# A change to a kernel

A Trainium2 kernel in raw Bass. Each change is traced through the code before it is run; then its result is given, and at the end why.

## The inputs

From the reference program:

~~~python
D_MODEL = 1024
BATCH = 1
SEQ = 512
DEPTH = 1
DEC_BATCH = 8
DEC_SEQ = 16
PAST_LEN = 256
CHUNK = 64
N_META = 16
META_CHUNK = -1
Q_BLOCK = 128
D_CONV = D_MODEL
CONV_W = 3
N_HEADS = 8
D_QK = 64
D_V = 2 * D_QK
D_ATTN = N_HEADS * D_V
PROJ_SIZES = (D_CONV, D_CONV, D_CONV, N_HEADS * 2 * D_QK, N_HEADS * 2 * D_QK, D_ATTN, D_MODEL, D_MODEL)
PROJ_SPLITS = (D_CONV, 2 * D_CONV, 3 * D_CONV, 3 * D_CONV + N_HEADS * 2 * D_QK, 3 * D_CONV + N_HEADS * 4 * D_QK, 3 * D_CONV + N_HEADS * 4 * D_QK + D_ATTN, 3 * D_CONV + N_HEADS * 4 * D_QK + D_ATTN + D_MODEL)
D_PROJ = 3 * D_CONV + N_HEADS * 4 * D_QK + D_ATTN + 2 * D_MODEL
N_GROUPS = 4
EXP_PER_GROUP = 8
N_EXPERTS = N_GROUPS * EXP_PER_GROUP
TOP_K_INNER = 2
D_EXPERT = D_MODEL // 4
ALPHA = (2.0 * DEPTH) ** 0.25
BETA = (8.0 * DEPTH) ** -0.25
LN_EPS = 1e-5
RMS_EPS = 1e-5
kernel_name = 'hybrid_conv_diffattn_hmoe_stream_step'
_drawn_inputs = setup_inputs
def setup_inputs(seed: int = 0) -> dict:
    key = jax.random.key(seed)
    ks = jax.random.split(key, 24)
    nrm = jax.random.normal
    f32 = jnp.float32
    return {
        'x_prompt': nrm(ks[0], (BATCH, SEQ, D_MODEL), f32),
        'x_sample': nrm(ks[1], (DEC_BATCH, DEC_SEQ, D_MODEL), f32),
        'cache_k': nrm(ks[2], (DEPTH, DEC_BATCH, N_META + PAST_LEN, N_HEADS, 2 * D_QK), f32),
        'cache_v': nrm(ks[3], (DEPTH, DEC_BATCH, N_META + PAST_LEN, N_HEADS, D_V), f32),
        'state_conv': nrm(ks[4], (DEPTH, DEC_BATCH, CONV_W - 1, D_CONV), f32),
        'meta_tokens': nrm(ks[5], (N_META, D_MODEL), f32),
        'w_in': nrm(ks[6], (DEPTH, D_MODEL, D_PROJ), f32) * D_MODEL ** -0.5,
        'conv_w': nrm(ks[7], (DEPTH, CONV_W, D_CONV), f32) * CONV_W ** -0.5,
        'lambda_qk': nrm(ks[8], (DEPTH, 4, D_QK), f32) * 0.1,
        'subln_g': 1.0 + 0.02 * nrm(ks[9], (DEPTH, D_V), f32),
        'w_branch': nrm(ks[10], (DEPTH, 2, D_CONV, D_MODEL), f32) * D_CONV ** -0.5,
        'w_out': nrm(ks[11], (DEPTH, D_MODEL, D_MODEL), f32) * (D_MODEL ** -0.5 * BETA),
        'ln1_g': 1.0 + 0.02 * nrm(ks[12], (DEPTH, D_MODEL), f32),
        'ln1_b': 0.02 * nrm(ks[13], (DEPTH, D_MODEL), f32),
        'w_group': nrm(ks[14], (DEPTH, D_MODEL, N_GROUPS), f32) * D_MODEL ** -0.5,
        'b_group': 0.01 * nrm(ks[15], (DEPTH, N_GROUPS), f32),
        'w_router': nrm(ks[16], (DEPTH, D_MODEL, N_EXPERTS), f32) * D_MODEL ** -0.5,
        'b_router': 0.01 * nrm(ks[17], (DEPTH, N_EXPERTS), f32),
        'w_gate_up': nrm(ks[18], (DEPTH, N_EXPERTS, D_MODEL, 2 * D_EXPERT), f32) * D_MODEL ** -0.5,
        'w_down': nrm(ks[19], (DEPTH, N_EXPERTS, D_EXPERT, D_MODEL), f32) * (D_EXPERT ** -0.5 * BETA),
        'ln2_g': 1.0 + 0.02 * nrm(ks[20], (DEPTH, D_MODEL), f32),
        'ln2_b': 0.02 * nrm(ks[21], (DEPTH, D_MODEL), f32),
    }
def setup_inputs(seed=0):
    import zlib
    import numpy as np
    out = dict(_drawn_inputs(seed))
    spreads = {}
    factors = {'subln_g': 6.148, 'b_group': 174.034, 'b_router': 8.0, 'ln2_g': 25.573, 'ln2_b': 23.831}
    for name, (base, spread) in spreads.items():
        noise = np.random.default_rng([zlib.crc32(name.encode()), seed]).standard_normal(out[name].shape)
        drawn = base * np.exp(spread * noise) if base else spread * noise
        out[name] = jnp.asarray(drawn.astype(out[name].dtype))
    for name, factor in factors.items():
        out[name] = (out[name] * factor).astype(out[name].dtype)
    return out
~~~

## The kernel

This version passes the check below. Parts that the changes do not touch are left out, as marked.

~~~python
from contextlib import ExitStack
import concourse.bass as bass
import numpy as np
from concourse import mybir
F32 = mybir.dt.float32
F32R = mybir.dt.float32r
U32 = mybir.dt.uint32
I32 = mybir.dt.int32
ALU = mybir.AluOpType
ACT = mybir.ActivationFunctionType
AX = mybir.AxisListType
P = 128
D = 1024
KT = D // P
META, SEQ, STREAMS, NEW, PAST = 16, 512, 8, 16, 256
SAMPLE = STREAMS * NEW
T = META + SEQ + SAMPLE
TOK = SEQ + SAMPLE
HALF = T // 2
TB = TOK // P
# ... lines 21 to 25 left out
LAM_INIT = 0.2
ALPHA = 2.0 ** 0.25
EPS = 1e-5
# ... lines 29 to 34 stand in the diff
ROUND = 1.5 * 2 ** 23
NONE = 1 << 15
COL = {"h": 0, "bg": D, "cg": 2 * D, "q": 3 * D, "k": 4 * D, "v": 5 * D, "gc": 6 * D, "ga": 7 * D}
UNITS = ["h", "cg", "bg", "gc", "ga", "k", "v", "q"]
NU = len(UNITS)
C_ID, C_SPREAD, C_MASK, C_UPPER = 0, 128, 384, 640
C_GROUP, C_EXPERT, C_BLOCK, C_FIRST, C_SIGN, C_TOKEN, C_COLUMN = 768, 800, 832, 848, 880, 881, 892
C_END = C_COLUMN + P
def constants():
# ... lines 44 to 46 left out
    for g in range(2):
        for r in range(P):
            s, q = 4 * g + r // 32, r % 16
            c[r, C_SPREAD + P * g + 16 * s + q] = 1.0
            c[r, C_MASK + P * g:C_MASK + P * (g + 1)] = np.where(row // 16 == s, 0.0, MASKED)
# ... lines 52 to 61 left out
def wait(eng, sem, value):
    if not isinstance(value, int) or value > 0:
        eng.wait_ge(sem, value)
def slab(nc, ctx, name, floats):
    base = (nc.sbuf_base + 31) // 32 * 32
    ctx.enter_context(nc.sbuf_tensor(name, [P, floats], F32))
    return lambda name, shape, dt, at: nc.alloc_sbuf_tensor_at(name, shape, dt, offset=base + 4 * at)
def project_and_attend(nc, d, keep):
    with ExitStack() as ctx:
        sb = lambda name, shape, dt=F32: ctx.enter_context(nc.sbuf_tensor(name, shape, dt))
        pb = lambda name, shape: ctx.enter_context(nc.psum_tensor(name, shape, F32))
        sem = lambda name: ctx.enter_context(nc.semaphore(name))
# ... lines 74 to 76 left out
        w_hi, w_lo = sb("w_hi", [P, 2, KT, P], F32R), sb("w_lo", [P, 2, KT, P], F32R)
# ... lines 78 to 101 left out
        x_rows = [buf[:, 8 * n:8 * n + 8, :].rearrange("p a b -> p (a b)") for buf in (k_cache, v_cache) for n in range(2)]
# ... lines 103 to 107 left out
        square, root, ones, eps, gain = sb("square", [P, TOK]), sb("root", [P, TOK]), sb("ones", [P, P]), sb("eps", [P, 1]), sb("gain", [P, 2])
# ... lines 109 to 114 left out
        ident = const[:, C_ID:C_ID + P]
# ... lines 116 to 121 left out
        s = {n: sem("a_" + n) for n in names}
        x_in = [sem(f"a_x_in{b}") for b in range(TB)]
        w_in_sem = [sem("a_w_in0"), sem("a_w_in1")]
        gate_stored = [sem("a_gate_stored0"), sem("a_gate_stored1")]
        gate_in = [sem("a_gate_in0"), sem("a_gate_in1")]
        evicted = [sem("a_evicted0"), sem("a_evicted1")]
# ... lines 128 to 217 left out
        def _(pe):
# ... lines 219 to 303 left out
            def turn_cache(i, f):
                if f % 2 == 0:
                    bank, full, free, n = bank_t, "t_full", "t_free", fill_t(i, f // 2)
                else:
                    bank, full, free, n = bank_o, "o_full", "o_free", fill_o(i, f // 2) + 1
# ... lines 309 to 437 left out
        def _(act):
# ... lines 439 to 510 left out
            def take_turned(i, b):
                act.wait_ge(s["t_full"], fill_t(i, T_PROMPT + b) + 1)
                act.copy(mixT[:, 0:b + 1, P * b:P * (b + 1)], bank_t[:, 0:P * (b + 1)].rearrange("p (t q) -> p t q", q=P))
                cols = slice(P * b, P * (b + 1))
                act.copy(mixT_meta[0:32, cols], meta_T[b]).then_inc(s["t_free"], 1)
# ... lines 516 to 519 left out
            def take_rows(i, n):
                if n == 0:
                    wait(act, s["kv_stored"], 96 * i)
                rows = (k_rows, v_rows)[n]
# ... lines 524 to 633 left out
        def _(v):
# ... lines 635 to 637 left out
                v.tensor_tensor(w_lo[:, u % 2], w_raw[:, u % 2], w_hi[:, u % 2].bitcast(F32), ALU.subtract).then_inc(s["split_lo"], 1)
# ... lines 639 to 674 left out
            def evict_cg(i):
# ... lines 676 to 687 left out
                for t in (2, 1, 0):
                    tap = taps[:, bass.ds(i, 1), t:t + 1].rearrange("p a b -> p (a b)")
                    to = conv[:, SEQ:TOK].rearrange("p (s q) -> p s q", q=NEW)
# ... lines 691 to 727 left out
            def scale_rows(i):
                for g in range(2):
                    v.wait_ge(exp_done[g], fill_s(i, 0) + 1)
                v.reciprocal(row_scale[:], row_sum[:])
                v.drain()
                v.tensor_scalar(row_scale[:], row_scale[:], lam[:, 5:6], None, ALU.mult)
# ... lines 734 to 749 left out
            def take_turned(i, b):
                v.wait_ge(s["t_free"], fill_t(i, T_PROMPT + b) + 1)
                cols = slice(P * b, P * (b + 1))
                v.tensor_tensor(mixT_meta[32:64, cols], meta_T[b], mixT_meta[0:32, cols].bitcast(F32),
                                ALU.subtract).then_inc(s["mix_meta_lo"], 1)
                v.tensor_copy(mixT_meta[64:96, cols], mixT_meta[0:32, cols].bitcast(F32)).then_inc(s["mix_meta_copied"], 1)
# ... lines 756 to 771 left out
            def split_conv():
                for k in range(KT):
                    v.wait_ge(s["yc_hi_done"], k + 1)
                    v.tensor_tensor(x_lo[:, k, 0:TOK], yc[:, k], x_hi[:, k, 0:TOK].bitcast(F32), ALU.subtract).then_inc(s["yc_lo_done"], 1)
            def split_head(k):
                v.wait_ge(s["ya_hi_done"], k + 1)
                v.tensor_tensor(ya_lo[:, k], ya[:, k], ya_hi[:, k].bitcast(F32), ALU.subtract).then_inc(s["ya_lo_done"], 1)
            def evict_branch(br, m, par):
                n = BRANCH[br] + m
                v.wait_ge(s["gate_ready"], KT * br + m + 1)
                for half in range(2):
                    cols = slice(TOK // 2 * half, TOK // 2 * (half + 1))
                    v.wait_ge(s["half_done"], 2 * n + half + 1)
                    to = one(yc, m, cols) if br == 0 else gated[:, cols]
                    v.tensor_tensor(to, bank_u[half][:, 0:TOK // 2], gate[:, par, cols], ALU.mult).then_inc(evicted[half], 1)
            def norm_and_evict(i):
# ... lines 788 to 797 left out
                v.scalar_tensor_tensor(y, y, gain[:, 1:2], root[:], ALU.mult, ALU.mult).then_inc(s["normed"], 1)
# ... lines 799 to 853 left out
            def second_branch(q, par, end):
# ... lines 855 to 859 left out
                if end:
                    v.wait_ge(s["gate_ready"], 2 * KT)
                    for half in range(2):
# ... lines 863 to 866 left out
                        v.tensor_tensor(one(yc, m, cols), gated[:, cols], one(yc, m, cols), ALU.add).then_inc(s["merged_done"], 1)
# ... lines 868 to 872 left out
                v.tensor_tensor(one(yc, m), gated, one(yc, m), ALU.add).then_inc(s["merged_done"], 1)
                v.wait_ge(s["merged_hi"], m + 1)
                v.tensor_tensor(one(x_lo, m), one(yc, m), one(x_hi, m).bitcast(F32), ALU.subtract)
            turns(v, body, second_branch)
def route(nc, d, keep):
    with ExitStack() as ctx:
        sb = lambda name, shape, dt=F32: ctx.enter_context(nc.sbuf_tensor(name, shape, dt))
        sem = lambda name: keep["sem"]("r_" + name)
        m_hi, m_lo, const, h = keep["x_hi"], keep["x_lo"], keep["const"], keep["h"]
        eid, hot, over, expd, weights, soft = keep["eid"], keep["hot"], keep["over"], keep["expd"], keep["weights"], keep["soft"]
        ident = const[:, C_ID:C_ID + P]
        up, down = keep["up_raw"][0], keep["down_raw"][0]
        w_raw = [keep["w_out_raw"][:, k, :] for k in range(2)]
        w_raw += keep["w_out_late"] + [up[:, 2 * k:2 * k + 2, :].rearrange("p a n -> p (a n)") for k in range(3)]
# ... lines 887 to 898 stand in the diff
        ones = sb("ones1", [P, P])
        above_count, spare_f = sb("above_count", [1, EXPERTS, TB - 1]), sb("spare_f", [1, 1])
        column, choice_id = keep["column"], sb("choice_id", [P, 2 * TB])
        work, rank = sb("work", [P, 2, 2, EXPERTS]), sb("rank", [P, 2, TB])
        place, of_block = sb("place", [P, TB, 2, P]), sb("of_block", [P, TB, 2, 2 * EXPERTS])
        empty = sb("empty", [P, 2 * EXPERTS])
        choice, token = keep["choice"], keep["token"]
        ps = keep["ps"]
# ... lines 907 to 922 stand in the diff
            for k in range(2, 4):
                sp.dma_start(x_rows[:, k - 2], d["x_prompt"][0, P * (k - 2):P * (k - 1), :]).then_inc(x_loaded[k - 2], 16)
# ... lines 925 to 934 stand in the diff
            sp.wait_ge(split_lo, KT)
# ... lines 936 to 958 stand in the diff
                        pe.matmul(out, m_hi[:, k, rows], w_hi[:, k, cols], start=(k == 0), stop=False)
                        pe.matmul(out, m_lo[:, k, rows], w_hi[:, k, cols], start=False, stop=False)
# ... lines 961 to 985 stand in the diff
                          start=(b == 0), stop=True, skip_group_check=True)
                out = bank_c[:, EXPERTS * (b + 1):EXPERTS * (TB + 1)].rearrange("p (t e) -> p t e", e=EXPERTS)
                pe.matmul(out, ones[:], both[:, b:b + 1, :].to_broadcast((P, TB - b, EXPERTS)),
                          start=False, stop=True, skip_group_check=True).then_inc(prefixed, 1)
            def table(b):
                pe.wait_ge(placed, 2 * (b + 1))
                if b < TB - 1:
                    pe.wait_ge(blocks_placed, b + 1)
                for n in range(2):
                    last = pe.matmul(bank_table[:, 0:2 * EXPERTS], place[:, b, n, :], of_block[:, b, n, :],
                                     start=(b == 0 and n == 0), stop=(b == TB - 1 and n == 1))
                if b == TB - 1:
                    last.then_inc(table_done, 1)
# ... lines 999 to 1027 stand in the diff
                act.wait_ge(w_loaded[k], 16)
                act.copy(w_hi[:, k], w_raw[k]).then_inc(split_hi, 1)
# ... lines 1030 to 1048 stand in the diff
            for x in range(2):
                act.copy(down_hi[:, 0, x, :], down_raw[:, x, :]).then_inc(keep["down_hi_done"], 1)
            act.wait_ge(shifted_ready, TB)
            act.activation(expd[:], shifted[:], ACT.Exp).then_inc(exp_done, 1)
            act.wait_ge(weights_ready, 1)
            act.activation(keep["diag_alpha"], ident, ACT.Copy, scale=ALPHA)
            for b in range(TB):
# ... lines 1056 to 1062 stand in the diff
                for n in range(2):
                    for x, which in enumerate((TB * n + b, b)):
# ... lines 1065 to 1075 stand in the diff
            for j in range(2):
                g.indirect_dma_start(out=keep["rows"][:, j, :], out_offset=None, in_=d["h_rows"],
                                     in_offset=bass.IndirectOffsetOnAxis(ap=token[:, j:j + 1], axis=0),
                                     bounds_check=TOK - 1, oob_is_err=False).then_inc(rows_in[j], 16)
        def vector(v):
            for k in range(KT):
# ... lines 1082 to 1129 stand in the diff
                v.max_index(idx8[:], top8[:], masked[:])
                v.tensor_tensor(shifted[:, b, 4:5], top8[:, 1:2], top8[:, 0:1], ALU.subtract).then_inc(shifted_ready, 1)
                v.drain()
                v.tensor_copy(picks[:, b, :], idx8[:, 0:2]).then_inc(picked, 1)
                v.drain()
                for n in range(2):
                    v.tensor_scalar(hot[:, n, b, :], const[:, C_EXPERT:C_EXPERT + EXPERTS], picks[:, b, n:n + 1], None, ALU.is_equal)
                v.drain()
                v.tensor_tensor(both[:, b, :], hot[:, 0, b, :], hot[:, 1, b, :], ALU.add).then_inc(both_ready, 1)
            def select(b0, b1):
                n = b1 - b0
                v.wait_ge(prefixed, b1)
                ahead = bank_c[:, EXPERTS * b0:EXPERTS * b1].rearrange("p (a b e) -> p a b e", a=1, e=EXPERTS).to_broadcast((P, 2, n, EXPERTS))
                v.tensor_tensor(work[:, :, 0:n, :], hot[:, :, b0:b1, :], ahead, ALU.mult)
                v.drain()
                v.tensor_reduce(rank[:, :, b0:b1], work[:, :, 0:n, :], AX.X, ALU.add)
                v.drain()
# ... lines 1147 to 1165 stand in the diff
            v.drain()
            v.tensor_tensor(soft[:, 2, :], soft[:, 0, :], soft[:, 1, :], ALU.mult)
            v.drain()
            v.reciprocal(weights[:, 0, :], soft[:, 2, :])
# ... lines 1170 to 1174 left out
            v.scalar_tensor_tensor(token[:, 0:EXPERTS], bank_table[:, EXPERTS:2 * EXPERTS], -1.0, empty[:, EXPERTS:2 * EXPERTS], ALU.add, ALU.add).then_inc(token_ready, 1)
            v.scalar_tensor_tensor(choice[:, 0:EXPERTS], bank_table[:, 0:EXPERTS], -1.0, empty[:, 0:EXPERTS], ALU.add, ALU.add)
            v.tensor_copy(over[:], bank_c[:, 0:EXPERTS * (TB + 1)].rearrange("p (b e) -> p b e", e=EXPERTS))
            v.drain()
            v.tensor_tensor(above_count[:], over[0:1, TB:TB + 1, :].rearrange("p a e -> p e a").to_broadcast((1, EXPERTS, TB - 1)),
                            const[0:1, C_FIRST + 1:C_FIRST + TB].rearrange("p (a x) -> p a x", a=1).to_broadcast((1, EXPERTS, TB - 1)), ALU.is_gt)
# ... lines 1181 to 1185 left out
            for x in range(3):
                t = slice(2 * x, 2 * x + 2)
                v.wait_ge(keep["up_hi_done"], x + 1)
                v.tensor_tensor(up_lo[:, t, :], keep["up_raw"][0][:, t, :], up_hi[:, t, :].bitcast(F32), ALU.subtract).then_inc(keep["up_lo_done"], 1)
        return {"sync": sync, "tensor": tensor, "scalar": scalar, "gpsimd": gpsimd, "vector": vector}
def run_experts(nc, d, keep):
    with ExitStack() as ctx:
        sb = lambda name, shape, dt=F32: ctx.enter_context(nc.sbuf_tensor(name, shape, dt))
        sem = lambda name: keep["sem"]("e_" + name)
        const, eid = keep["const"], keep["eid"]
        ident = const[:, C_ID:C_ID + P]
        up_raw, down_raw, (up_hi, up_lo), (down_hi, down_lo) = keep["up_raw"], keep["down_raw"], keep["up_parts"], keep["down_parts"]
        rows, y_rows = keep["rows"], keep["y_rows"]
# ... lines 1199 to 1205 left out
        two = lambda n: [sem(n + "0"), sem(n + "1")]
        rows_in, y_stored = keep["rows_in"], two("y_stored")
        up_in, down_in, up_hi_done, up_lo_done, down_hi_done, down_lo_done = (
            keep[n] for n in ("up_in", "down_in", "up_hi_done", "up_lo_done", "down_hi_done", "down_lo_done"))
        (up_used, down_used, x_turned, x_hi_done, x_lo_done,
         silu_done, act_done, a_turned, a_hi_done, a_lo_done, y_taken) = (sem(n) for n in (
             "up_used", "down_used", "x_turned",
             "x_hi_done", "x_lo_done", "silu_done", "act_done", "a_turned", "a_hi_done", "a_lo_done", "y_taken"))
        spare_laid, spare_table, spare_ready = (sem(n) for n in ("spare_laid", "spare_table", "spare_ready"))
# ... lines 1215 to 1226 left out
        free = y_rows[:].rearrange("p a n -> p (a n)")
        cut = lambda at, n: free[:, at:at + n]
        place = cut(0, 2 * TB * P).rearrange("p (n b c) -> p n b c", n=2, c=P)
# ... lines 1230 to 1245 left out
        def sync(sp):
            def body(j, n, par, first, left):
# ... lines 1248 to 1257 left out
                wait(sp, up_lo_done, 4 * j - 4)
                sp.dma_start(up_raw[par][:].rearrange("p (a b) n -> p a (b n)", b=2), up).then_inc(up_in[par], 16)
                wait(sp, down_lo_done, 2 * j - 2)
# ... lines 1261 to 1267 left out
        def gpsimd(g):
            def gather(j):
                wait(g, x_turned, 2 * (j - 1))
# ... lines 1271 to 1290 left out
        def tensor(pe):
            def turn_rows(j, n, par):
                pe.wait_ge(rows_in[par], 16 * (n + 1))
                for half in range(2):
                    wait(pe, x_lo_done, 2 * j - 1 + half)
                    for k in range(4):
                        kk = 4 * half + k
# ... lines 1298 to 1366 left out
        def scalar(act):
            def split_up(j, n, par, parts=range(4)):
                act.wait_ge(up_in[par], 16 * (n + 1))
                for x in parts:
                    wait(act, up_used, 4 * j - 3 + x)
                    act.copy(up_hi[:, 2 * x:2 * x + 2, :], up_raw[par][:, 2 * x:2 * x + 2, :]).then_inc(up_hi_done, 1)
# ... lines 1373 to 1414 left out
        def vector(v):
            def split_up(j, par, parts=range(4)):
                for x in parts:
                    v.wait_ge(up_hi_done, 4 * j + x + 1)
                    s = slice(2 * x, 2 * x + 2)
                    v.tensor_tensor(up_lo[:, s, :], up_raw[par][:, s, :], up_hi[:, s, :].bitcast(F32), ALU.subtract).then_inc(up_lo_done, 1)
# ... lines 1421 to 1506 left out
def combine(nc, d, keep):
    with ExitStack() as ctx:
        sb = lambda name, shape, dt=F32: ctx.enter_context(nc.sbuf_tensor(name, shape, dt))
        sem = lambda name: keep["sem"]("c_" + name)
        h = keep["h"]
        ln_g, ln_b, small_in = keep["ln2_g"], keep["ln2_b"], keep["ln2_in"]
        diag, diag_alpha = keep["diag"], keep["diag_alpha"]
        stats, mv, scratch, eps = keep["stats2"], keep["mv2"], keep["scratch2"], keep["eps2"]
# ... lines 1515 to 1517 left out
        summed, var_ready, root_done, taken, scaled, rescaled, y_ready, last_ready, y_stored = (sem(n) for n in (
            "summed", "var_ready", "root_done", "taken", "scaled", "rescaled", "y_ready", "last_ready", "y_stored"))
        halves = [slice(512 * x, 512 * (x + 1)) for x in range(2)]
# ... lines 1521 to 1560 left out
        def vector(v):
# ... lines 1562 to 1568 left out
            def center(b):
                y = picked[:, b, 0, :]
                if b < LAST:
                    v.scalar_tensor_tensor(y, bank_y[b % 4], mv[:, b, 0:1], ln_g, ALU.subtract, ALU.mult).then_inc(taken, 1)
                else:
                    for cols in halves:
                        v.scalar_tensor_tensor(y[:, cols], bank_y[b % 4][:, cols], mv[:, b, 0:1], ln_g[:, cols], ALU.subtract, ALU.mult)
                v.wait_ge(root_done, b + 1)
                v.reciprocal(scratch[:, b, 1:2], scratch[:, b, 0:1])
                v.drain()
                if b < LAST:
                    v.sem_inc(scaled, 1)
                else:
                    for cols in halves:
                        v.scalar_tensor_tensor(y[:, cols], y[:, cols], scratch[:, b, 1:2], ln_b[:, cols], ALU.mult, ALU.add).then_inc(last_ready, 1)
# ... lines 1584 to 1588 left out
def program(nc, d):
    with ExitStack() as ctx:
        sb = lambda name, shape, dt=F32: ctx.enter_context(nc.sbuf_tensor(name, shape, dt))
        x_place = slab(nc, ctx, "x_slab", 2 * KT * T)
        x_hi, x_lo = x_place("x_hi", [P, KT, T], F32R, 0), x_place("x_lo", [P, KT, T], F32R, KT * T)
        keep = {"x_hi": x_hi, "x_lo": x_lo, "const": sb("const_sb", [P, C_COLUMN]), "yc": sb("yc", [P, KT, TOK]), "ya": sb("ya", [P, KT, TOK]),
                "weights": sb("weights", [P, 2, TB]), "soft": sb("soft", [P, 3, TB]), "expd": sb("expd", [P, TB, 8]), "eid": sb("eid", [1, SPARE + 1], I32),
                "choice": sb("choice", [P, BLOCKS], U32), "token": sb("token", [P, BLOCKS], U32)}
# ... lines 1597 to 1600 left out
        sem = lambda name: ctx.enter_context(nc.semaphore(name))
# ... lines 1602 to 1606 left out
        free = keep["ya"][:].rearrange("p k t -> p (k t)")
        keep["w_out_late"] = [free[:, D * k:D * (k + 1)] for k in range(3)]
        keep.update(ln2_g=free[:, 0:D], ln2_b=free[:, D:2 * D], ln2_in=sem("ln2_in"))
        late = free[:, 3 * D:5 * D]
        small = sb("small2", [P, TB * 18 + 1])
        keep.update(diag=late[:, 0:2 * TB * P].rearrange("p (b n c) -> p b n c", b=TB, n=2), diag_alpha=late[:, 2 * TB * P:2 * TB * P + P],
                    diag_ready=sem("diag_ready"), spare_counted=sem("spare_counted"), sem=sem,
                    stats2=small[:, 0:12 * TB].rearrange("p (b x) -> p b x", b=TB), mv2=small[:, 12 * TB:14 * TB].rearrange("p (b x) -> p b x", b=TB),
                    scratch2=small[:, 14 * TB:18 * TB].rearrange("p (b x) -> p b x", b=TB), eps2=small[:, 18 * TB:18 * TB + 1])
# ... lines 1616 to 1619 left out
        with nc.sbuf_tensor("hot", [P, 2, TB, EXPERTS], F32) as hot, nc.sbuf_tensor("over", [P, TB + 1, EXPERTS], F32) as over, \
                nc.sbuf_tensor("column", [P, P], F32) as column, \
                nc.sbuf_tensor("first_up", [P, KT, 512], F32) as up, nc.sbuf_tensor("first_down", [P, 2, D], F32) as down, \
                nc.sbuf_tensor("w_hi_space", [P, KT * D], F32R) as w_hi, nc.sbuf_tensor("w_lo_space", [P, KT * D], F32R) as w_lo:
# ... lines 1624 to 1667 left out
    for name, shape in OUTPUTS.items():
# ... lines 1669 to 1672 left out
~~~

## The check

Each version is built for the chip and then run in the instruction-level simulator with its race detector on. The run must end, and the outputs must be finite and agree with the reference within bounds. A version can fail by a data race, a semaphore race, a deadlock, NaN or inf, wrong values, a read of memory that it has not written, or a refusal by the build. The simulator fills memory that was never written with NaN and refuses most reads of bytes that still belong to an earlier tile.

## Change 1, to the kernel above

~~~diff
--- before.py
+++ after.py
@@ -29,6 +29,7 @@
 SCALE = 64 ** -0.5
 MASKED = -1e30
 EXPERTS, PER_GROUP, GROUPS = 32, 8, 4
+ROUTED, ROUTED_AT = 8 + EXPERTS, 8
 DE = 256
 SPARE = (2 * TOK) // (P + 1)
 BLOCKS = EXPERTS + SPARE
@@ -887,12 +888,14 @@
         w_hi, w_lo = (keep[n][:].rearrange("p (k n) -> p k n", n=D) for n in ("w_hi_space", "w_lo_space"))
         x_rows = sb("rx_rows", [P, 2, D])
         free = keep["ya"][:].rearrange("p k t -> p (k t)")
-        pre, hT = free[:, 0:2 * D].rearrange("p (b n) -> p b n", n=D), free[:, 2 * D:3 * D].rearrange("p (k c) -> p k c", k=KT)
+        pre, preT = free[:, 0:2 * D].rearrange("p (b n) -> p b n", n=D), free[:, 2 * D:3 * D].rearrange("p (k c) -> p k c", k=KT)
         ln_g, ln_b = free[:, 3 * D:4 * D], free[:, 4 * D:5 * D]
-        w_router, b_router = sb("w_router_sb", [P, KT, 36]), sb("b_router_sb", [P, 36])
-        stats, mv, scratch, eps = sb("stats", [P, 12]), sb("mv", [P, 2]), sb("scratch1", [P, 4]), sb("eps1", [P, 1])
-        logits = sb("logits", [P, EXPERTS])
-        group8, top8, idx8 = sb("group8", [P, 8]), sb("top8", [P, 8]), sb("idx8", [P, 8], U32)
+        w_router, b_router, ln_rows = sb("w_router_sb", [P, KT, ROUTED]), sb("b_router_sb", [P, ROUTED]), sb("ln_rows", [2 * KT, P])
+        w_scaled = sb("w_scaled", [P, KT, ROUTED])
+        folded, fold_in = sb("folded", [P, 2, ROUTED]), sb("fold_in", [P, 2, ROUTED])
+        stats, mv, root, rstd, eps = sb("stats", [P, 12]), sb("mv", [P, TB, 2]), sb("root1", [P, TB]), sb("rstd", [P, TB]), sb("eps1", [P, 1])
+        raw_logits, logits = sb("raw_logits", [P, ROUTED]), sb("logits", [P, ROUTED])
+        top8, idx8 = sb("top8", [P, 8]), sb("idx8", [P, 8], U32)
         group_f, picks = sb("group_f", [P, 1]), sb("picks", [P, TB, 2])
         masked, both = sb("masked", [P, EXPERTS]), sb("both", [P, TB, EXPERTS])
         shifted = sb("shifted", [P, TB, 8])
@@ -907,16 +910,19 @@
         bank = [[ps(0), ps(1)], [ps(6), ps(5)]]
         bank_h, bank_l, bank_c = [ps(2), ps(3)], ps(4), ps(7)
         bank_table = bank[1][0]
-        tile_logits = lambda b: bank_l[:, 64 * b:64 * b + 36] if b < TB - 1 else bank_h[0][:, 0:36]
+        tile_logits = lambda b: bank_l[:, 64 * b:64 * b + ROUTED] if b < TB - 1 else bank_h[0][:, 0:ROUTED]
+        weighted_bias = place[:].rearrange("p b n c -> p (b n c)")[:, 0:KT * ROUTED].rearrange("p (k n) -> p k n", k=KT)
         w_loaded, rows_in = keep["w_out_in"], keep["rows_in"]
         x_loaded, h_stored = ([sem(f"{n}{x}") for x in range(2)] for n in ("x_loaded", "h_stored"))
-        small_in, split_hi, split_lo, out_done, taken = (sem(n) for n in ("small_in", "split_hi", "split_lo", "out_done", "taken"))
-        var_ready, root_done, h_ready, h_turned, h_taken, logits_done, logits_taken = (sem(n) for n in (
-            "var_ready", "root_done", "h_ready", "h_turned", "h_taken", "logits_done", "logits_taken"))
+        small_in, split_hi, split_lo, strip_done, pre_ready = (sem(n) for n in ("small_in", "split_hi", "split_lo", "strip_done", "pre_ready"))
+        var_ready, root_done, rstd_ready, h_ready, pre_turned, turned_taken, logits_done, logits_taken = (sem(n) for n in (
+            "var_ready", "root_done", "rstd_ready", "h_ready", "pre_turned", "turned_taken", "logits_done", "logits_taken"))
+        ln_turned, fold_ready, fold_done = sem("ln_turned"), sem("fold_ready"), sem("fold_done")
+        ln_columns = bank_c[:, 2 * ROUTED:2 * ROUTED + 2 * KT]
         picked, shifted_ready, both_ready, prefixed, blocks_placed, placed, table_done, token_ready, consts_done = (sem(n) for n in (
             "picked", "shifted_ready", "both_ready", "prefixed", "blocks_placed", "placed", "table_done", "token_ready", "consts_done"))
         exp_done, weights_ready = sem("exp_done"), sem("weights_ready")
-        SMALL = 16 * 7
+        SMALL = 16 * 9
         def sync(sp):
             for k in range(5, KT):
                 sp.dma_start(w_raw[k], d["w_out"][0, P * k:P * (k + 1), :]).then_inc(w_loaded[k], 16)
@@ -925,10 +931,12 @@
             sp.dma_start(column[:], d["const"][:, C_COLUMN:C_END]).then_inc(small_in, 16)
             sp.dma_start(ln_g, d["ln1_g"].to_broadcast((P, D))).then_inc(small_in, 16)
             sp.dma_start(ln_b, d["ln1_b"].to_broadcast((P, D))).then_inc(small_in, 16)
-            sp.dma_start(b_router[:, 0:4], d["b_group"].to_broadcast((P, 4))).then_inc(small_in, 16)
-            sp.dma_start(b_router[:, 4:36], d["b_router"].to_broadcast((P, 32))).then_inc(small_in, 16)
-            sp.dma_start(w_router[:, :, 0:4], d["w_group"][0].rearrange("(k p) n -> p k n", p=P)).then_inc(small_in, 16)
-            sp.dma_start(w_router[:, :, 4:36], d["w_router"][0].rearrange("(k p) n -> p k n", p=P)).then_inc(small_in, 16)
+            sp.dma_start(b_router[:, 0:GROUPS], d["b_group"].to_broadcast((P, GROUPS))).then_inc(small_in, 16)
+            sp.dma_start(b_router[:, ROUTED_AT:ROUTED], d["b_router"].to_broadcast((P, EXPERTS))).then_inc(small_in, 16)
+            sp.dma_start(w_router[:, :, 0:GROUPS], d["w_group"][0].rearrange("(k p) n -> p k n", p=P)).then_inc(small_in, 16)
+            sp.dma_start(w_router[:, :, ROUTED_AT:ROUTED], d["w_router"][0].rearrange("(k p) n -> p k n", p=P)).then_inc(small_in, 16)
+            for x, name in enumerate(("ln1_g", "ln1_b")):
+                sp.dma_start(ln_rows[KT * x:KT * (x + 1), :], d[name].rearrange("o (k p) -> (o k) p", p=P)).then_inc(small_in, 16)
             def load_expert(e):
                 sp.dma_start(keep["up_raw"][e][:].rearrange("p (a b) n -> p a (b n)", b=2), d["w_gate_up"][0, e].rearrange("(a p b) n -> p a (b n)", p=P, b=2)).then_inc(keep["up_in"][e], 16)
                 sp.dma_start(keep["down_raw"][e][:], d["w_down"][0, e].rearrange("(k p) n -> p k n", p=P)).then_inc(keep["down_in"][e], 16)
@@ -936,23 +944,33 @@
             load_expert(0)
             for b in range(2, TB):
                 src = d["x_prompt"][0, P * b:P * (b + 1), :] if b < QB else d["x_sample"].rearrange("s q d -> (s q) d")
-                sp.wait_ge(taken, b - 1)
+                sp.wait_ge(pre_ready, 2 * (b - 1))
                 sp.dma_start(x_rows[:, b % 2], src).then_inc(x_loaded[b % 2], 16)
             for b in range(TB - 1):
-                sp.wait_ge(h_ready, 2 * (b + 1))
+                sp.wait_ge(h_ready, b + 1)
                 sp.dma_start(d["h_rows"][P * b:P * (b + 1), :], h[:, b, :]).then_inc(h_stored[b % 2], 16)
-            sp.wait_ge(h_ready, 2 * TB)
+            sp.wait_ge(h_ready, TB)
             sp.dma_start(d["h_rows"][P * (TB - 1):TOK, :], h[:, TB - 1, :]).then_inc(h_stored[(TB - 1) % 2], 16)
             load_expert(1)
             sp.dma_start(keep["ln2_g"], d["ln2_g"].to_broadcast((P, D))).then_inc(keep["ln2_in"], 16)
             sp.dma_start(keep["ln2_b"], d["ln2_b"].to_broadcast((P, D))).then_inc(keep["ln2_in"], 16)
         def tensor(pe):
             def out_rows(b):
-                wait(pe, taken, b - 1)
+                wait(pe, pre_ready, 2 * (b - 1))
+                rows = slice(P * b, P * (b + 1))
                 for k in range(KT):
-                    if k == 6 and b > 0:
-                        turn_h(b - 1)
-                    rows = slice(P * b, P * (b + 1))
+                    if b == 0 and k == 6:
+                        turn_ln()
+                    if b == 1 and k == 2:
+                        fold()
+                    if b > 1 and k == 1:
+                        prefix(b - 2)
+                    if b > 0 and k == 3:
+                        turn(b - 1, 0)
+                        turn(b - 1, 1)
+                    if b > 0 and k == 6:
+                        router(b - 1, 0)
+                        router(b - 1, 1)
                     strips = [(bank[b % 2][x][:], slice(512 * x, 512 * (x + 1))) for x in range(2)]
                     pe.wait_ge(split_hi, k + 1)
                     for out, cols in strips:
@@ -961,25 +979,51 @@
                     pe.wait_ge(split_lo, k + 1)
                     for out, cols in strips:
                         last = pe.matmul(out, m_hi[:, k, rows], w_lo[:, k, cols], start=False, stop=(k == KT - 1))
-                last.then_inc(out_done, 1)
-            def turn_h(b):
-                wait(pe, h_taken, 2 * b)
-                for half in range(2):
-                    pe.wait_ge(h_ready, 2 * b + half + 1)
-                    for k in range(4):
-                        kk = 4 * half + k
-                        last = pe.transpose(bank_h[half][:, P * k:P * (k + 1)], h[:, b, P * kk:P * (kk + 1)], ident)
-                    last.then_inc(h_turned, 1)
-            def router(b):
-                if b == 0:
-                    pe.wait_ge(small_in, SMALL)
-                elif b < TB - 1:
+                        if k == KT - 1:
+                            last.then_inc(strip_done, 1)
+            def out_rows_by_strip(b):
+                wait(pe, pre_ready, 2 * (b - 1))
+                rows = slice(P * b, P * (b + 1))
+                for x in range(2):
+                    out, cols = bank[b % 2][x][:], slice(512 * x, 512 * (x + 1))
+                    for k in range(KT):
+                        if x == 0 and k == 1:
+                            prefix(b - 2)
+                        if x == 0 and k == 3:
+                            turn(b - 1, 0)
+                            turn(b - 1, 1)
+                        if x == 0 and k == 6:
+                            router(b - 1, 0)
+                            router(b - 1, 1)
+                        if x == 1 and k == 5:
+                            prefix(b - 1)
+                        if x == 1 and k == 6:
+                            turn(b, 0)
+                        pe.matmul(out, m_hi[:, k, rows], w_hi[:, k, cols], start=(k == 0), stop=False)
+                        pe.matmul(out, m_lo[:, k, rows], w_hi[:, k, cols], start=False, stop=False)
+                        last = pe.matmul(out, m_hi[:, k, rows], w_lo[:, k, cols], start=False, stop=(k == KT - 1))
+                    last.then_inc(strip_done, 1)
+            def turn_ln():
+                pe.wait_ge(small_in, SMALL)
+                pe.transpose(ln_columns, ln_rows[:], ident[0:2 * KT, 0:2 * KT]).then_inc(ln_turned, 1)
+            def fold():
+                pe.wait_ge(fold_ready, 1)
+                pe.matmul(bank_c[:, 0:2 * ROUTED], ones[:], fold_in[:].rearrange("p x n -> p (x n)"), start=True, stop=True).then_inc(fold_done, 1)
+            def turn(b, half):
+                wait(pe, turned_taken, 2 * b)
+                pe.wait_ge(pre_ready, 2 * b + half + 1)
+                for k in range(4):
+                    kk = 4 * half + k
+                    last = pe.transpose(bank_h[half][:, P * k:P * (k + 1)], pre[:, b % 2, P * kk:P * (kk + 1)], ident)
+                last.then_inc(pre_turned, 1)
+            def router(b, half):
+                if half == 0 and 0 < b < TB - 1:
                     pe.wait_ge(logits_taken, b)
-                for k in range(KT):
-                    if k % 4 == 0:
-                        pe.wait_ge(h_taken, 2 * b + k // 4 + 1)
-                    last = pe.matmul(tile_logits(b), hT[:, k, :], w_router[:, k, :], start=(k == 0), stop=(k == KT - 1))
-                last.then_inc(logits_done, 1)
+                pe.wait_ge(turned_taken, 2 * b + half + 1)
+                for k in range(4 * half, 4 * half + 4):
+                    last = pe.matmul(tile_logits(b), preT[:, k, :], w_scaled[:, k, :], start=(k == 0), stop=(k == KT - 1))
+                if half == 1:
+                    last.then_inc(logits_done, 1)
             def prefix(b):
                 pe.wait_ge(both_ready, b + 1)
                 pe.matmul(bank_c[:, EXPERTS * b:EXPERTS * (b + 1)], const[:, C_UPPER:C_UPPER + P], both[:, b, :],
@@ -999,29 +1043,23 @@
             def keep_busy(n):
                 for _ in range(n):
                     pe.matmul(ps(5), w_lo[:, KT - 1, 0:P], w_lo[:, KT - 1, 0:512], start=True, stop=True)
-            for b in range(TB):
+            for b in range(TB - 1):
                 out_rows(b)
-                if b > 0:
-                    router(b - 1)
-                if b == 0:
-                    pe.wait_ge(consts_done, 1)
-                if b > 1:
-                    prefix(b - 2)
-            pe.wait_ge(taken, TB - 1)
+            out_rows_by_strip(TB - 1)
+            router(TB - 1, 0)
             table(0)
             table(1)
-            keep_busy(9)
-            turn_h(TB - 1)
-            router(TB - 1)
-            keep_busy(5)
-            prefix(TB - 2)
+            keep_busy(1)
+            turn(TB - 1, 1)
+            keep_busy(2)
+            router(TB - 1, 1)
             table(2)
-            keep_busy(6)
+            table(3)
+            keep_busy(11)
             prefix(TB - 1)
             keep_busy(4)
-            table(TB - 2)
             table(TB - 1)
-            keep_busy(22)
+            keep_busy(19)
             keep["keep_busy"] = keep_busy
         def scalar(act):
             for k in range(KT):
@@ -1030,19 +1068,25 @@
             up_raw, down_raw, (up_hi, _), (down_hi, _) = keep["up_raw"][0], keep["down_raw"][0], keep["up_parts"], keep["down_parts"]
             def split_up(x):
                 act.copy(up_hi[:, 2 * x:2 * x + 2, :], up_raw[:, 2 * x:2 * x + 2, :]).then_inc(keep["up_hi_done"], 1)
+            def take_turned(b, half):
+                act.wait_ge(pre_turned, 2 * b + half + 1)
+                wait(act, logits_done, b)
+                act.copy(preT[:, 4 * half:4 * half + 4, :], bank_h[half][:].rearrange("p (k c) -> p k c", k=4)).then_inc(turned_taken, 1)
+            def take_root(b):
+                act.wait_ge(var_ready, b + 1)
+                act.activation(root[:, b:b + 1], mv[:, b, 1:2], ACT.Sqrt, bias=eps[:, 0:1], scale=1.0).then_inc(root_done, 1)
             act.wait_ge(consts_done, 1)
-            for b in range(TB):
-                if b == TB - 1:
-                    act.wait_ge(out_done, TB)
-                    act.wait_ge(keep["up_in"][0], 16)
-                    split_up(0)
-                    split_up(1)
-                act.wait_ge(var_ready, b + 1)
-                act.activation(scratch[:, 0:1], mv[:, 1:2], ACT.Sqrt, bias=eps[:, 0:1], scale=1.0).then_inc(root_done, 1)
-                for half in range(2):
-                    act.wait_ge(h_turned, 2 * b + half + 1)
-                    wait(act, logits_done, b)
-                    act.copy(hT[:, 4 * half:4 * half + 4, :], bank_h[half][:].rearrange("p (k c) -> p k c", k=4)).then_inc(h_taken, 1)
+            for b in range(TB - 1):
+                take_root(b)
+                take_turned(b, 0)
+                take_turned(b, 1)
+            take_turned(TB - 1, 0)
+            act.wait_ge(strip_done, 2 * TB)
+            act.wait_ge(keep["up_in"][0], 16)
+            split_up(0)
+            take_turned(TB - 1, 1)
+            take_root(TB - 1)
+            split_up(1)
             split_up(2)
             split_up(3)
             act.wait_ge(keep["down_in"][0], 16)
@@ -1056,7 +1100,7 @@
                 for n in range(2):
                     last = act.activation(keep["diag"][:, b, n, :], ident, ACT.Copy, scale=weights[:, n, b:b + 1])
             last.then_inc(keep["diag_ready"], 1)
-            act.activation(scratch[:, 2:3], scratch[:, 0:1], ACT.Silu)
+            act.activation(root[:, 0:1], rstd[:, 0:1], ACT.Silu)
         def gpsimd(g):
             def blocks(b):
                 g.wait_ge(picked, b + 1)
@@ -1065,11 +1109,19 @@
                         last = g.tensor_scalar(of_block[:, b, n, EXPERTS * x:EXPERTS * (x + 1)], const[:, C_EXPERT:C_EXPERT + EXPERTS],
                                                picks[:, b, n:n + 1], choice_id[:, which:which + 1], ALU.is_equal, ALU.mult)
                 last.then_inc(blocks_placed, 1)
-            for b in range(TB - 2):
+            def scale_rows(b):
+                g.wait_ge(var_ready, b + 1)
+                g.scalar_tensor_tensor(h[:, b, :], pre[:, b % 2, :], mv[:, b, 0:1], ln_g, ALU.subtract, ALU.mult)
+                g.drain()
+                g.wait_ge(rstd_ready, b + 1)
+                g.scalar_tensor_tensor(h[:, b, :], h[:, b, :], rstd[:, b:b + 1], ln_b, ALU.mult, ALU.add).then_inc(h_ready, 1)
+            g.wait_ge(small_in, SMALL)
+            for b in range(TB - 1):
+                scale_rows(b)
                 blocks(b)
-            g.wait_ge(out_done, TB)
+            g.wait_ge(strip_done, 2 * TB)
             g.memset(keep["rows"][:], 0.0)
-            blocks(TB - 2)
+            scale_rows(TB - 1)
             g.wait_ge(h_stored[0], 48)
             g.wait_ge(h_stored[1], 32)
             g.wait_ge(token_ready, 1)
@@ -1082,48 +1134,71 @@
                 v.wait_ge(split_hi, k + 1)
                 v.tensor_tensor(w_lo[:, k], w_raw[k], w_hi[:, k].bitcast(F32), ALU.subtract).then_inc(split_lo, 1)
             v.memset(ones[:], 1.0)
-            v.memset(group8[:], MASKED)
             v.memset(shifted[:], 0.0)
             v.tensor_scalar(choice_id[:], const[:, C_TOKEN:C_TOKEN + 2 * TB], 1.0, None, ALU.add)
             v.memset(keep["eps2"], EPS)
             v.memset(eps[:], EPS).then_inc(consts_done, 1)
             v.wait_ge(small_in, SMALL)
             halves = [slice(512 * x, 512 * (x + 1)) for x in range(2)]
+            def fold():
+                v.memset(b_router[:, GROUPS:ROUTED_AT], MASKED)
+                v.memset(w_scaled[:], 0.0)
+                v.memset(weighted_bias, 0.0)
+                v.drain()
+                v.wait_ge(ln_turned, 1)
+                for cols in (slice(0, GROUPS), slice(ROUTED_AT, ROUTED)):
+                    shape = (P, KT, cols.stop - cols.start)
+                    for x, to in enumerate((w_scaled[:], weighted_bias)):
+                        v.tensor_tensor(to[:, :, cols], w_router[:, :, cols], ln_columns[:, KT * x:KT * (x + 1)].rearrange("p (k a) -> p k a", a=1).to_broadcast(shape), ALU.mult)
+                v.drain()
+                v.tensor_reduce(fold_in[:, 0, :], w_scaled[:].rearrange("p k n -> p n k"), AX.X, ALU.add)
+                v.tensor_reduce(fold_in[:, 1, :], weighted_bias.rearrange("p k n -> p n k"), AX.X, ALU.add)
+                v.drain()
+                v.sem_inc(fold_ready, 1)
+            def take_fold():
+                v.wait_ge(fold_done, 1)
+                v.tensor_scalar(folded[:, 0, :], bank_c[:, 0:ROUTED], -1.0, None, ALU.mult)
+                v.tensor_tensor(folded[:, 1, :], bank_c[:, ROUTED:2 * ROUTED], b_router[:], ALU.add)
+                v.drain()
+            def add_rows(b, x):
+                cols = halves[x]
+                v.wait_ge(strip_done, 2 * b + x + 1)
+                v.scalar_tensor_tensor(pre[:, b % 2, cols], x_rows[:, b % 2, cols], ALPHA, bank[b % 2][x][:], ALU.mult, ALU.add).then_inc(pre_ready, 1)
+            def count_rows(b, x):
+                v.bn_stats(stats[:, 6 * x:6 * x + 6], pre[:, b % 2, halves[x]])
+            def variance(b):
+                v.drain()
+                v.bn_aggr(mv[:, b, :], stats[:]).then_inc(var_ready, 1)
+            def invert(b):
+                v.wait_ge(root_done, b + 1)
+                v.reciprocal(rstd[:, b:b + 1], root[:, b:b + 1]).then_inc(rstd_ready, 1)
+                v.drain()
             def norm(b):
-                v.wait_ge(out_done, b + 1)
                 v.wait_ge(x_loaded[b % 2], 16 * (b // 2 + 1))
-                p = pre[:, b % 2, :]
-                for strip, cols in enumerate(halves):
-                    last = v.scalar_tensor_tensor(p[:, cols], x_rows[:, b % 2, cols], ALPHA, bank[b % 2][strip][:], ALU.mult, ALU.add)
-                last.then_inc(taken, 1)
-                v.drain()
-                for x, cols in enumerate(halves):
-                    v.bn_stats(stats[:, 6 * x:6 * x + 6], p[:, cols])
-                v.drain()
-                v.bn_aggr(mv[:], stats[:]).then_inc(var_ready, 1)
-                v.drain()
-                for cols in halves:
-                    v.scalar_tensor_tensor(p[:, cols], p[:, cols], mv[:, 0:1], ln_g[:, cols], ALU.subtract, ALU.mult)
-                v.wait_ge(root_done, b + 1)
-                v.reciprocal(scratch[:, 1:2], scratch[:, 0:1])
-                v.drain()
-                for cols in halves:
-                    v.scalar_tensor_tensor(h[:, b, cols], p[:, cols], scratch[:, 1:2], ln_b[:, cols], ALU.mult, ALU.add).then_inc(h_ready, 1)
+                wait(v, h_ready, b - 1)
+                for x in range(2):
+                    add_rows(b, x)
+                v.drain()
+                for x in range(2):
+                    count_rows(b, x)
+                variance(b)
+                invert(b)
             def pick(b):
                 v.wait_ge(logits_done, b + 1)
-                v.tensor_tensor(group8[:, 0:GROUPS], tile_logits(b)[:, 0:GROUPS], b_router[:, 0:GROUPS], ALU.add)
-                v.tensor_tensor(logits[:], tile_logits(b)[:, GROUPS:GROUPS + EXPERTS], b_router[:, GROUPS:GROUPS + EXPERTS], ALU.add).then_inc(logits_taken, 1)
-                v.drain()
-                v.max(top8[:], group8[:])
-                v.drain()
-                v.max_index(idx8[:], top8[:], group8[:])
-                v.tensor_tensor(shifted[:, b, 0:GROUPS], group8[:, 0:GROUPS], top8[:, 0:1].to_broadcast((P, GROUPS)), ALU.subtract)
+                v.scalar_tensor_tensor(raw_logits[:], folded[:, 0, :], mv[:, b, 0:1], tile_logits(b), ALU.mult, ALU.add).then_inc(logits_taken, 1)
+                v.drain()
+                v.scalar_tensor_tensor(logits[:], raw_logits[:], rstd[:, b:b + 1], folded[:, 1, :], ALU.mult, ALU.add)
+                v.drain()
+                v.max(top8[:], logits[:, 0:8])
+                v.drain()
+                v.max_index(idx8[:], top8[:], logits[:, 0:8])
+                v.tensor_tensor(shifted[:, b, 0:GROUPS], logits[:, 0:GROUPS], top8[:, 0:1].to_broadcast((P, GROUPS)), ALU.subtract)
                 v.drain()
                 v.tensor_copy(group_f[:], idx8[:, 0:1])
                 v.drain()
                 v.tensor_scalar(masked[:], const[:, C_GROUP:C_GROUP + EXPERTS], group_f[:, 0:1], MASKED, ALU.not_equal, ALU.mult)
                 v.drain()
-                v.tensor_tensor(masked[:], masked[:], logits[:], ALU.add)
+                v.tensor_tensor(masked[:], masked[:], logits[:, ROUTED_AT:ROUTED], ALU.add)
                 v.drain()
                 v.max(top8[:], masked[:])
                 v.drain()
@@ -1147,19 +1222,33 @@
                 for b in range(b0, b1):
                     for x in range(2):
                         v.tensor_scalar(place[:, b, x, :], column[:], rank[:, x, b:b + 1], None, ALU.is_equal).then_inc(placed, 1)
+            fold()
             norm(0)
-            for b in range(1, TB):
+            take_fold()
+            pick(0)
+            for b in range(1, TB - 1):
                 norm(b)
-                if b > 1:
-                    select(b - 2, b - 1)
-                pick(b - 1)
-            pick(TB - 1)
+                pick(b)
+                select(b - 1, b)
+            last = TB - 1
+            v.wait_ge(x_loaded[last % 2], 16 * (last // 2 + 1))
+            v.wait_ge(h_ready, last - 1)
+            add_rows(last, 0)
+            v.drain()
+            count_rows(last, 0)
+            select(last - 1, last)
+            add_rows(last, 1)
+            v.drain()
+            count_rows(last, 1)
+            variance(last)
+            invert(last)
+            pick(last)
             b = TB - 1
             for n in range(2):
                 for x, which in enumerate((TB * n + b, b)):
                     v.tensor_scalar(of_block[:, b, n, EXPERTS * x:EXPERTS * (x + 1)], const[:, C_EXPERT:C_EXPERT + EXPERTS],
                                     picks[:, b, n:n + 1], choice_id[:, which:which + 1], ALU.is_equal, ALU.mult)
-            select(TB - 2, TB)
+            select(TB - 1, TB)
             v.wait_ge(exp_done, 1)
             v.tensor_reduce(soft[:, 0, :], expd[:, :, 0:GROUPS], AX.X, ALU.add)
             v.tensor_scalar(soft[:, 1, :], expd[:, :, 4], 1.0, None, ALU.add)
~~~

### Trace

1. Hunks in order.
 - Constants: ROUTED = 40, ROUTED_AT = 8.
 - Buffers: `hT` becomes `preT`. New `ln_rows`, `w_scaled`, `folded`, `fold_in`, `root`, `rstd`, `raw_logits`; `mv` is now per tile.
 - Names: `tile_logits` is 40 wide, `weighted_bias` lies over `place`, `ln_columns` is `bank_c` 80:96. New semaphores; SMALL = 144.
 - sync: padded router loads, two `ln_rows` loads, `h_ready` now counts one per tile.
 - tensor: transposes `pre` instead of `h`, adds `turn_ln`, `fold`, split `router`, a by-strip last tile, and moved prefixes and tables.
 - scalar: `take_turned` and `take_root`, with the last root after the last turn.
 - gpsimd: `scale_rows` writes `h`; `blocks` runs for 0..3.
 - vector: fold, split norm, new pick, and `select` moved after `pick`.

2. Small loads. There are column, ln_g, ln_b, two biases, two router weights and two `ln_rows`: 9 × 16 = 144, which equals SMALL. `ln_rows` [16,128] transposes with `ident[0:16, 0:16]` to [128,16]. Column k holds gain k*128+p, matching `(k p)` in `w_router`.

3. Padding columns 4:8. `w_router` is never loaded there, but the products use only slices 0:4 and 8:40. `w_scaled` and `weighted_bias` are zeroed first, and `b_router` gets MASKED there. No unwritten read results.

4. Arithmetic. With g the gain, raw = pre·(g w), folded0 = -Σ g w and folded1 = Σ b w + b_router. (raw + mean·folded0)·rstd + folded1 equals the old logits. Padding becomes -1e30 and loses the max. Each vector instruction names one PSUM tensor at most. Values hold.

5. Fold ordering. `ones`, `w_scaled` and `fold_in` reach PE through a drain and `v.sem_inc(fold_ready, 1)`, which replaces the removed PE wait on `consts_done`. `prefix(0)` overwrites `bank_c` after `both_ready` 1, which `pick(0)` raises after `take_fold` and its drain. Ordered.

6. Are the out banks free? `out_rows(2)` waits for `pre_ready` 2, so tile 0 has been read. The by-strip tile 4 waits for 6, so tile 2 has been read. `table(0)` overwrites ps(6), last read by tile 3. `turn(3, 1)` waited for `pre_ready` 8 before it. The removed `taken` wait is covered.

7. Is `pre` reused too early? `norm(2)` waits for `h_ready` 1 (gpsimd finished tile 0) and `strip_done` 5, which follows `turn(0, ·)` in `out_rows(1)`. For tile 4 the values are `h_ready` 3 and `strip_done` 9, after `turn(2, ·)`. Safe.

8. Later, sync loads `ln2_g` into `free[:, 0:D]`, which is `pre` slot 0, after `h_ready` 5. PE reads that slot in `turn(4, 1)`. The chain is `pre_turned` 10, `take_turned(4, 1)`, `take_root(4)`, `rstd_ready` 5, `h_ready` 5. That closes it.

9. Progress at the end. Strip 0 of tile 4 runs `prefix(2)` on `both_ready` 3. Strip 1 runs `prefix(3)` on 4, then `turn(4, 0)` on `pre_ready` 9. Vector's `select(2,3)` needs `prefixed` 3, `add_rows(4,0)` needs `strip_done` 9 and `select(3,4)` needs `prefixed` 4; all are reached. `table(3)` needs `placed` 8 and `blocks_placed` 4. `router(4,1)` needs `turned_taken` 10, `prefix(4)` needs `both_ready` 5. No cycle appears.

10. Who reads `bank_c` while a prefix writes it? Before, vector ran `select(b - 2, b - 1)` and then `pick(b - 1)`, so `both_ready` also covered the earlier select. Now it runs `norm(b)`, `pick(b)`, `select(b - 1, b)`, and `both_ready` b+1 fires before the select reads PSUM. A middle trip: `prefix(1)` is in `out_rows(3)`, which first waits for `pre_ready` 4. `norm(2)` raises that after `select(0, 1)`. Covered.

11. Last trip: `prefix(3)` sits in the by-strip tile 4 at x == 1, k == 5. PE's waits before it are `pre_ready` 6, `both_ready` 3, `pre_ready` 7 and 8, `turned_taken` 6 to 8, `logits_taken` 3, then `both_ready` 4. The vector increments behind them come no later than `pick(3)`. `select(2, 3)` follows `pick(3)` and reads `bank_c` columns 64:96 in `v.tensor_tensor(work..., ahead, ALU.mult)`. The first increment after it, `pre_ready` 9, is waited for only at k == 6, after `prefix(3)`.

12. So `prefix(3)` writes `bank_c` columns 96:128 and 128:192 while vector may read 64:96 of that bank on the same partitions. The columns are disjoint, but the Trainium skill's PSUM page says TensorE writing and VectorE reading one bank and quadrant together raises a collision whatever the columns. If PE is already parked on `both_ready` 4, the two start almost together.

13. Remaining place: `ln_g` and `ln_b` are `free[:, 3D:5D]`, and so is `late`, holding `diag` (3D to 3D+1280) and `diag_alpha`. Vector used to read `ln_g` and `ln_b` before raising `weights_ready`. Now gpsimd's `scale_rows(4)` reads them.

14. Scalar writes `diag_alpha` and `diag` after `act.wait_ge(weights_ready, 1)`. In the printed lines no vector, PE or scalar wait follows gpsimd's tile 4: `h_ready` reaches vector only as 3, and `blocks_placed` 4 is raised before `scale_rows(4)`. The vector lines around the `weights_ready` increment are left out. On the printed lines this is a second unordered pair: a gpsimd read against a scalar write of the same bytes.

15. Other operands. gpsimd's `scalar_tensor_tensor` touches SBUF only, with a drain between its dependent halves. `router(4, 0)` opens its group in `bank_h[0]`, and tables and `keep_busy` use ps(6) and ps(5), so the group is undisturbed. Space growth is small.

16. Weighing. Values, counts and progress look right. Two orderings were lost: `prefix(3)` against `select(2, 3)` in `bank_c`, met first, and the diag writes against gpsimd's last use of `ln_g`/`ln_b`. Both are pairs that nothing printed orders, so the forecast is a data race report, probably on the PSUM bank.

Verdict before the run: it fails with a data race (chance of passing: 8 in 100).

### Result

The version was refused by the build.

~~~text
ValueError: I-8493: Engine Pool is invalid for TensorScalarPtr instruction. Must be DVE. A scalar_tensor_tensor runs only on the Vector engine (DVE), and the compiler refuses the program. Use nc.vector.scalar_tensor_tensor
  line 1735, in program: @block.gpsimd
  line 1738, in _: stage["gpsimd"](g)
  line 1120, in gpsimd: scale_rows(b)
  line 1114, in scale_rows: g.scalar_tensor_tensor(h[:, b, :], pre[:, b % 2, :], mv[:, b, 0:1], ln_g, ALU.subtract, ALU.mult)
~~~

## Trying a fix

The message names `g.scalar_tensor_tensor` in `scale_rows`, line 1114, reached from line 1120: this form builds only on the Vector engine. The change moved the normalisation of `h` to gpsimd with both such calls; step 15 checked only memory and drains. gpsimd already uses `tensor_scalar` with two pointer scalars in `blocks`, so that form plus two `tensor_tensor` calls keeps the work there. The move also needs what step 14 missed an edge for: scalar must wait for `h_ready` TB before writing over `ln_g` and `ln_b`. Step 10 is wrong as well: `norm(1)` raises `pre_ready` 4, before `select(0, 1)`, so `prefix(1)`, `prefix(2)` and `prefix(3)` all lack the order of step 12. Putting `select(b - 1, b)` before `pick(b)` restores it through `both_ready`.

~~~diff
--- before.py
+++ after.py
@@ -1096,4 +1096,5 @@
             act.activation(expd[:], shifted[:], ACT.Exp).then_inc(exp_done, 1)
             act.wait_ge(weights_ready, 1)
+            act.wait_ge(h_ready, TB)
             act.activation(keep["diag_alpha"], ident, ACT.Copy, scale=ALPHA)
             for b in range(TB):
@@ -1112,8 +1113,10 @@
             def scale_rows(b):
                 g.wait_ge(var_ready, b + 1)
-                g.scalar_tensor_tensor(h[:, b, :], pre[:, b % 2, :], mv[:, b, 0:1], ln_g, ALU.subtract, ALU.mult)
+                g.wait_ge(rstd_ready, b + 1)
+                g.tensor_scalar(h[:, b, :], pre[:, b % 2, :], mv[:, b, 0:1], rstd[:, b:b + 1], ALU.subtract, ALU.mult)
                 g.drain()
-                g.wait_ge(rstd_ready, b + 1)
-                g.scalar_tensor_tensor(h[:, b, :], h[:, b, :], rstd[:, b:b + 1], ln_b, ALU.mult, ALU.add).then_inc(h_ready, 1)
+                g.tensor_tensor(h[:, b, :], h[:, b, :], ln_g, ALU.mult)
+                g.drain()
+                g.tensor_tensor(h[:, b, :], h[:, b, :], ln_b, ALU.add).then_inc(h_ready, 1)
             g.wait_ge(small_in, SMALL)
             for b in range(TB - 1):
@@ -1229,6 +1232,6 @@
             for b in range(1, TB - 1):
                 norm(b)
+                select(b - 1, b)
                 pick(b)
-                select(b - 1, b)
             last = TB - 1
             v.wait_ge(x_loaded[last % 2], 16 * (last // 2 + 1))
~~~

The three Pool instructions compute the same affine result, and `h_ready` still rises once per tile. `prefix(b - 1)` precedes `router(b, 0)` on PE and needs only `pick(b - 1)`, so the moved select brings no cycle. The scalar wait is met by `scale_rows(4)`, which needs nothing scalar does afterwards. Rounding of `h` shifts slightly. The main risk is an ordering against left-out lines that the build refusal kept hidden; passing is more likely than not. Chance of passing: 76 in 100.

The patched version passed the check.

The run confirms that the build accepts the three Pool instructions and that the patched version passes; it was not run on a chip. The patch cures the refusal and keeps the normalisation of `h` on gpsimd. It gives up centring before `rstd_ready`. The swapped `select` and the `h_ready` wait were not tested alone, so neither is proven necessary to pass. A PE wait on `placed` before `prefix` could replace the swap.

## Why change 1 failed

The deciding rule is the builder's own: an instruction kind must be accepted on the engine that issues it, whatever its operands and waits. Before the change, the printed `norm` did this arithmetic with `v.scalar_tensor_tensor` throughout, so the rule was never touched. Refusal comes at the first call, in `scale_rows(0)`, so no program existed to run.

The trace in hindsight. Step 15 stopped short: "gpsimd's `scalar_tensor_tensor` touches SBUF only, with a drain between its dependent halves". That sentence describes the operands and the order correctly, but the step assumed that the engine accepts the operation. In the printed kernel every such call carries `v.`, while gpsimd compute used `g.tensor_scalar`. That made the new engine and operation pair suspect.

Step 10 is also false: `norm(2)` raises `pre_ready` 5 and 6, not 4. The fault of steps 11 and 12 was therefore not confined to the last trip. The patched version does not have it. One detail of step 11 is false too: the first increments after the read in `select(2, 3)` are its own on `placed`, 5 and 6, not `pre_ready` 9. PE first waits for `placed` in `table(0)`, after `prefix(3)`, so the missing order stands.

The pair that step 14 named is closed there by `act.wait_ge(h_ready, TB)`. Whether the left-out vector lines around the `weights_ready` increment already ordered it cannot be told from the printed code. Neither pair was reported: the build stopped first, and the patched version already orders both.

To carry over. When a change moves arithmetic from the Vector engine to gpsimd, check that each instruction kind is accepted on Pool before checking its memory and order; `scalar_tensor_tensor` is not. A build refusal comes ahead of any race.
